# A change to a kernel

A Trainium2 kernel in raw Bass. Each change is traced through the code before it is run; then its result is given, and at the end why.

## The inputs

From the reference program:

~~~python
D_MODEL = 1024
BATCH = 1
SEQ = 256
DEPTH = 1
DEC_BATCH = 1
DEC_SEQ = 1024
PAST_LEN = 256
GRID_W = 64
N_HEADS = 8
HEAD_DIM = 64
V_DIM = 2 * HEAD_DIM
ATTN_WIDTH = N_HEADS * V_DIM
D_HYENA = D_MODEL // 2
HYENA_ORDER = 2
FILTER_EMB = 33
FILTER_HIDDEN = 64
D_FF = 4 * D_MODEL
ROPE_THETA = 10000.0
EPS = 1e-6
Q_BLOCK = 128
DECAY_TARGET = 1e-2
FAST_DECAY_PCT = 0.3
SLOW_DECAY_PCT = 1.5
Q_COLS = N_HEADS * 2 * HEAD_DIM
K_COLS = N_HEADS * 2 * HEAD_DIM
V_COLS = N_HEADS * V_DIM
HY_COLS = 3 * D_HYENA
GATE_COLS = 2 * D_MODEL
IN_COLS = Q_COLS + K_COLS + V_COLS + HY_COLS + GATE_COLS
SPLITS = (Q_COLS, Q_COLS + K_COLS, Q_COLS + K_COLS + V_COLS, Q_COLS + K_COLS + V_COLS + HY_COLS)
kernel_name = "diff_hyena_prefix_dit_step"
~~~

## The kernel

This version passes the check below. Parts that the changes do not touch are left out, as marked.

~~~python
from contextlib import ExitStack, contextmanager
import math
import numpy as np
import concourse.bass as bass
from concourse import mybir
F32 = mybir.dt.float32
F32R = mybir.dt.float32r
ALU = mybir.AluOpType
ACT = mybir.ActivationFunctionType
AX = mybir.AxisListType
P = 128
D = 1024
KD = D // P
CTX, LAT, PAST = 256, 1024, 256
T = CTX + LAT
# ... lines 16 to 30 left out
FIRST_ADA = 2 * KD
# ... lines 32 to 36 left out
    def sb(self, name, shape, dt=F32):
        return self.ctx.enter_context(self.nc.sbuf_tensor(f"{self.name}_{name}", shape, dt))
    def bank(self, name):
        return self.ctx.enter_context(self.nc.psum_tensor(f"{self.name}_{name}", [P, 512], F32))
    def sem(self, name):
        self.sems.append(self.nc.alloc_semaphore(name=f"{self.name}_{name}"))
        return self.sems[-1]
# ... lines 44 to 57 left out
def stage_consts(nc, g):
    LAM_INIT = 0.8 - 0.6 * math.exp(0.0)
    with stage(nc, "cst") as st:
        loaded, cleared, made, sig, done, lam_mm, lam_e = (
            st.sem(n) for n in ("loaded", "cleared", "made", "sig", "done", "lam_mm", "lam_e"))
        raw = st.sb("cond", [P, KD, 2])
# ... lines 64 to 67 left out
        bank = st.bank("b")
# ... lines 69 to 95 left out
        def _(dve):
            n = [0]
            def step(ins):
# ... lines 99 to 158 left out
        st.sem(n) for n in ("squared", "summed", "token_sums", "var_done", "std_done", "rstd_done", "diag_done",
                            "spread", "xn_done", "hf_done", "hi_done", "lo_done"))
# ... lines 161 to 189 left out
        mm = pe.matmul(b.p_sum[:, t:t + 1], b.acc[:, t * P:(t + 1) * P], g.ones[:, 0:1], start=True, stop=True)
    mm.then_inc(b.token_sums, 1)
    pe.wait_ge(b.diag_done, 1)
    for c, (at, n) in enumerate(CHUNKS):
# ... lines 194 to 202 left out
        for c, (at, n) in enumerate(CHUNKS):
# ... lines 204 to 206 left out
        for s, (at, n) in enumerate(SEGS):
# ... lines 208 to 221 left out
def products(pe, out, w_hi, w_lo, x_hi, x_lo, first, last):
    pe.matmul(out, w_hi, x_hi, start=first, stop=False)
    pe.matmul(out, w_hi, x_lo, start=False, stop=False)
    return pe.matmul(out, w_lo, x_hi, start=False, stop=last)
def stage_project(nc, g, h_hi, h_lo):
# ... lines 227 to 229 left out
    with stage(nc, "prj") as st:
        raw = [st.sb(f"raw{s}", [P, KD, P]) for s in range(2)]
# ... lines 232 to 236 left out
        bank = [st.bank(f"b{i}") for i in range(BANKS)]
# ... lines 238 to 241 left out
        raw_in = [st.sem(f"raw_in{s}") for s in range(2)]
# ... lines 243 to 249 left out
        def _(sp):
            def load(n, s):
                sp.dma_start(raw[s][:], g.d["w_proj"][n]).then_inc(raw_in[s], 16)
            def load_ada(n, s):
                sp.dma_start(wa[s][:], g.d["w_adaT"][n]).then_inc(wa_in[s], 16)
            def store(n, s):
                sp.wait_ge(evac, n * NC + NC + BANKS)
                sp.dma_start(g.projT[n], ob[s][:]).then_inc(stored[s], 16)
# ... lines 258 to 344 left out
def stage_values(nc, g, h_hi, h_lo):
    NB = D // 512
# ... lines 347 to 349 left out
    with stage(nc, "val") as st:
        raw = [st.sb(f"raw{j}", [P, KD // 2, 512]) for j in range(2)]
# ... lines 352 to 354 left out
        bank = [st.bank(f"b{i}") for i in range(4)]
        raw_in = [st.sem(f"raw_in{j}") for j in range(2)]
# ... lines 357 to 365 left out
        def _(sp):
            def load(n, j):
                rows = slice(j * (KD // 2), (j + 1) * (KD // 2))
                sp.dma_start(raw[j][:], g.d["w_v"][n, :, rows, :]).then_inc(raw_in[j], 16)
# ... lines 370 to 487 left out
def stage_attention(nc, g, o_all, l0_all):
    with stage(nc, "att") as st:
# ... lines 490 to 496 left out
        q_hi, q_lo = ([st.sb(f"q{x}{s}", [P, T], F32R) for s in range(2)] for x in ("hi", "lo"))
        k_hi, k_lo = ([st.sb(f"k{x}{s}", [P, KEYS], F32R) for s in range(2)] for x in ("hi", "lo"))
# ... lines 499 to 636 left out
        def _(act):
# ... lines 638 to 645 left out
            def move(i, u, r):
# ... lines 647 to 650 left out
                act.activation(aT[u % 2][:, at:at + nb], bank_a[:, 0:nb * P], ACT.Copy).then_inc(moved_a, 1)
            def split_head(i, s, first):
# ... lines 653 to 655 left out
                act.activation(q_hi[s][:], q_raw[s][:], ACT.Copy).then_inc(split, 1)
                act.wait_ge(rotated, 2 * (2 * i + s) + 2)
                act.activation(k_hi[s][:], k_raw[s][:], ACT.Copy).then_inc(split, 1)
            def output(i, u):
                act.wait_ge(pv, i * PAIR + u + 1)
                act.activation(o_all[:, bass.ds(i * PAIR + u, 1), :].rearrange("p u e -> p (u e)"), bank_b[:, 0:VD],
                               ACT.Copy).then_inc(o_out, 1)
# ... lines 663 to 686 left out
        def _(dve):
# ... lines 688 to 730 left out
            dve.tensor_tensor(q_lo[0][:], q_raw[0][:], q_hi[0][:], ALU.subtract).then_inc(q0_split, 1)
# ... lines 732 to 737 left out
def stage_attn_norm(nc, g, o_all, l0_all):
# ... lines 739 to 742 left out
    with stage(nc, "an") as st:
# ... lines 744 to 747 left out
        squared, summed, small, stdd, scaled, turned, out = (
            st.sem(n) for n in ("squared", "summed", "small", "stdd", "scaled", "turned", "out"))
# ... lines 750 to 774 left out
        def _(dve):
# ... lines 776 to 786 left out
            for n in range(N):
                m = dve.tensor_scalar(o_all[:, n], o_all[:, n], scale[:, n:n + 1], VD ** 0.5, ALU.mult, ALU.mult)
                if n % G == G - 1:
                    m.then_inc(scaled, 1)
        @block.tensor
        def _(pe):
            for n in range(NG):
                pe.wait_ge(scaled, n + 1)
# ... lines 795 to 797 left out
                    mm = pe.transpose(banks[n % 4][:, j * P:(j + 1) * P], o_all[:, n * G + j], g.ident[:])
                mm.then_inc(turned, 1)
LAT_FT, CTX_FT = LAT // P, CTX // P
FTILES = LAT_FT + CTX_FT
# ... lines 802 to 807 stand in the diff
FWD_U = 2 * LAT_FT + 1
INV_U = 4 * HALF_T[0] + 1
TWO_PI_HI = 6.28125
TWO_PI_LO = 2 * math.pi - TWO_PI_HI
ROUND = 1.5 * 2.0 ** 23
PI_F = 3.1415925
def even_tile(j):
    return j < LAT_FT // 2 if j < LAT_FT else j - LAT_FT < CTX_FT // 2
# ... lines 816 to 819 left out
def stage_filter_net(nc, g, h_hi, h_lo, w3_hi, w3_lo):
# ... lines 821 to 823 left out
    with stage(nc, "net") as st:
# ... lines 825 to 829 left out
        bank = [st.bank(f"b{i}") for i in range(len(MLP_CH))]
        loaded, mlp_mm, mlp, hs, w3s, fix = (st.sem(x) for x in ("loaded", "mlp_mm", "mlp", "hs", "w3s", "fix"))
        block = st.block()
        @block.sync
        def _(sp):
            for dst, src in ((emb[:], g.d["emb"]), (w1[:], g.d["filt_w1"]), (w2[:], g.d["filt_w2"]),
                             (vec[:], g.d["filt_vec"]), (w3[:], g.d["filt_w3"])):
                sp.dma_start(dst, src).then_inc(loaded, 16)
        @block.tensor
        def _(pe):
            pe.wait_ge(loaded, 16 * LOADS)
# ... lines 841 to 848 left out
        def _(act):
            act.wait_ge(loaded, 16 * LOADS)
            act.activation(w3_hi[:], w3[:], ACT.Copy).then_inc(w3s, 1)
# ... lines 852 to 855 left out
            act.activation(h_hi[:], h[:], ACT.Copy).then_inc(hs, 1)
        @block.gpsimd
        def _(pool):
            pool.wait_ge(w3s, 1)
            pool.tensor_tensor(w3_lo[:], w3[:], w3_hi[:], ALU.subtract).then_inc(w3s, 1)
            pool.wait_ge(w3s, 2)
        @block.vector
        def _(dve):
            dve.wait_ge(loaded, 16 * LOADS)
# ... lines 865 to 884 left out
            dve.tensor_tensor(h_lo[:], h[:], h_hi[:], ALU.subtract).then_inc(hs, 1)
            dve.wait_ge(hs, 2)
def stage_filters(nc, g, h_hi, h_lo, w3_hi, w3_lo):
    NB = 3
    UN = filter_units()
    with stage(nc, "flt") as st:
        decay = st.sb("decay", [P, 2 * HT, CH])
        wf = st.sb("wf", [P, FTILES])
        cb = st.sb("cb", [P, 2, CH])
        t = st.sb("t", [P, 4, CH])
        eo = [st.sb(f"eo{s}", [P, 5, CH]) for s in range(2)]
        wa = [st.sb(f"wa{s}", [P, KD, P]) for s in range(2)]
        pm = st.bank("mod")[:, 0:FIRST_ADA * 2].rearrange("p (u s) -> p u s", s=2)
# ... lines 898 to 915 stand in the diff
        EARLY = {8: 0, 15: 1}
        ADA_BY_PAIR = [2, 2, 2, 2, 2, 0, 0, 2, 2, 2]
        assert sum(ADA_BY_PAIR) == FIRST_ADA
        PAIRS = HALF_T[0] + HALF_T[1]
# ... lines 920 to 942 left out
        def _(sp):
            def load_ada(n):
                if n >= 2:
                    sp.wait_ge(ada_mm, n - 1)
                sp.dma_start(wa[n % 2][:], g.d["w_ada"][n]).then_inc(ada_in[n % 2], 16)
            first_order = sum(ADA_BY_PAIR[:PAIRS])
            sp.dma_start(decay[:], g.d["decay"]).then_inc(loaded, 16)
# ... lines 950 to 970 stand in the diff
                for n in range(sum(ADA_BY_PAIR[:k]), sum(ADA_BY_PAIR[:k + 1])):
                    pe.wait_ge(ada_in[n % 2], 16 * (n // 2 + 1))
                    for kk in range(KD):
                        mm = pe.matmul(pm[:, n, :], wa[n % 2][:, kk], g.silu[:, kk], start=(kk == 0),
                                       stop=(kk == KD - 1))
                    mm.then_inc(ada_mm, 1)
            def taps_of(o, p):
                k = o * PAIRS + p
                if k:
                    pe.wait_ge(mixed, k)
                for i in range(4):
                    tile = 2 * p + i // 2
                    mm = products(pe, bank[i][:], h_hi[:, tile * P:(tile + 1) * P], h_lo[:, tile * P:(tile + 1) * P],
                                  w3_hi[:, i % 2, o], w3_lo[:, i % 2, o], True, True)
                mm.then_inc(taps, 1)
            for o in range(2):
                for p in range(len(EARLY) if o else 0, PAIRS):
                    taps_of(o, p)
                    modulation(o * PAIRS + p)
                for u, (j, c) in enumerate(UN):
# ... lines 991 to 1013 stand in the diff
                if k:
                    act.wait_ge(mixed, k)
                for i in range(2):
                    a = act.activation(cb[:, i], bank[2 * i + 1][:], ACT.Copy)
                a.then_inc(copied, 1)
            def split(o, p):
                k = o * PAIRS + p
                act.wait_ge(made, k + 1)
                for i, x in enumerate(slots(p)):
                    act.activation(x_hi[:, x], eo[k % 2][:, i], ACT.Copy).then_inc(split_hi, 1)
            for o in range(2):
                if o:
                    act.wait_ge(spec_mm, len(UN))
                    split(1, 0)
                else:
                    copy(0, 0)
                for p in range(o, PAIRS):
# ... lines 1031 to 1042 stand in the diff
                pool.dma_start(g.spec[o, j, :, c, :], ob[m % OB][:]).then_inc(stored[m % OB], 16)
            for o in range(2):
                for p in range(PAIRS):
                    for i, x in enumerate(slots(p)):
                        pool.wait_ge(split_hi, o * SLOTS[PAIRS] + SLOTS[p] + i + 1)
                        pool.tensor_tensor(x_lo[:, x], eo[(o * PAIRS + p) % 2][:, i], x_hi[:, x], ALU.subtract
# ... lines 1049 to 1061 stand in the diff
        def _(dve):
            dve.wait_ge(loaded, 16 * LOADS)
            done = [0]
            def step(ins):
                ins.then_inc(step_done, 1)
                done[0] += 1
                dve.wait_ge(step_done, done[0])
            def pair(o, p):
                k = o * PAIRS + p
                eo_k = eo[k % 2]
                if k >= 2:
                    dve.wait_ge(split_lo, slots_before(k - 1))
                dve.wait_ge(copied, k + 1)
# ... lines 1075 to 1077 left out
                a.then_inc(mixed, 1)
                dve.wait_ge(mixed, k + 1)
# ... lines 1080 to 1095 left out
                dve.sem_inc(made, 1)
            for o in range(2):
                for p in range(len(EARLY) if o else 0, PAIRS):
                    pair(o, p)
                for u, (j, c) in enumerate(UN):
# ... lines 1101 to 1103 left out
                    dve.wait_ge(spec_mm, m + 1)
                    if m >= OB:
                        dve.wait_ge(stored[m % OB], 16 * (m // OB))
                    dve.tensor_scalar(ob[m % OB][:], bank[4 + m % NB][:], wf[:, j:j + 1], None, ALU.mult
                                      ).then_inc(scaled, 1)
            dve.wait_ge(ada_mm, FIRST_ADA)
            for s in range(2):
                a = dve.tensor_tensor(g.mod[:, 0:FIRST_ADA, s], pm[:, :, s], g.bada[:, 0:FIRST_ADA], ALU.add)
            a.then_inc(mod_done, 1)
            dve.wait_ge(mod_done, 1)
# ... lines 1114 to 1123 left out
def stage_turn(nc, g, z):
    with stage(nc, "tu") as st:
        conv = st.sb("conv", [P, 2 * CHT, T])
        x1 = st.sb("x1", [P, 2, HT, CH])
        bank = [st.bank(f"b{i}") for i in range(4)]
# ... lines 1129 to 1133 left out
        def _(sp):
# ... lines 1135 to 1140 left out
            sp.wait_ge(x1_out, 16 * HT)
# ... lines 1142 to 1154 left out
        def _(act):
            for n, (src, tile, mirror) in enumerate(JOBS):
                act.wait_ge(turned, n + 1)
                dst = x1[:, mirror, tile] if src else z[mirror][:, tile]
                act.activation(dst, bank[n % 4][:], ACT.Copy).then_inc(moved, 1)
# ... lines 1160 to 1162 left out
NU = FWD_U + INV_U
def runs_after_unit(m):
    o, u = divmod(m, NU)
    if u < FWD_U - 1:
        n = u + 1
    elif u == FWD_U - 1:
        n = FWD_RUNS
    elif u < NU - 1:
        n = FWD_RUNS + u - FWD_U + 1
# ... lines 1172 to 1201 stand in the diff
        def spectra(j):
# ... lines 1203 to 1218 stand in the diff
                for j in range(FTILES):
                    if j in (0, LAT_FT):
                        pe.wait_ge(fold_lo, o * HT + (HT if j else HALF_T[0]))
                    n = o * FTILES + j
                    if n >= 2:
                        pe.wait_ge(fwd_read, n - 1)
                    for c in range(2):
                        hi, lo = (e_hi, e_lo) if even_tile(j) == (c == 0) else (o_hi, o_lo)
                        if j < LAT_FT:
                            unit, at, tiles = 2 * j + c, 0, range(HALF_T[0])
# ... lines 1229 to 1238 stand in the diff
                    if n >= 2:
                        pe.wait_ge(q_read, n - 1)
                    for q in range(2):
                        for half in range(2):
                            hi, lo = (gs_hi, gs_lo) if half else (gc_hi, gc_lo)
                            odd = half ^ q
                            if i < HALF_T[0]:
                                unit, at = FWD_U + 4 * i + 2 * q + half, 0
                                tiles = range(LAT_FT // 2 * odd, LAT_FT // 2 * (odd + 1))
# ... lines 1248 to 1268 stand in the diff
                act.activation(o_hi[:, n % HT], scr[n % 2][:, 1], ACT.Copy).then_inc(fold_hi, 1)
            def split_product(n):
                j = n % FTILES
# ... lines 1272 to 1302 stand in the diff
                    act.activation(p_sb[n % 2][:], bank[4 + 2 * (n % 2)][:], ACT.Copy).then_inc(p_copied, 1)
                if o == 0:
                    split_fold(2 * HT - 1)
        @block.gpsimd
        def _(pool):
            def load_spec(n):
                o, j = divmod(n, FTILES)
                if n >= 2:
                    pool.wait_ge(fwd_read, n - 1)
                pool.dma_start(spec[n % 2][:, 0:spectra(j)], g.spec[o, j, :, 0:spectra(j), :]
# ... lines 1313 to 1330 stand in the diff
                    pool.wait_ge(bias_in, 16)
                pool.wait_ge(g_lo, 2 * (o + 1) * FTILES)
                for i in range(HT):
                    n = o * HT + i
                    if i >= 2:
# ... lines 1336 to 1346 stand in the diff
            def step(ins):
                ins.then_inc(step_sem, 1)
                n_steps[0] += 1
                dve.wait_ge(step_sem, n_steps[0])
            def fold(n):
                if n >= 2:
                    dve.wait_ge(fold_lo, n - 1)
# ... lines 1354 to 1381 stand in the diff
                    dve.tensor_tensor(w[:, 1], s[:], sp_[:, 1], ALU.mult)
                    dve.tensor_tensor(w[:, 2], s[:], sp_[:, SPEC - 1 if spectra(j) == SPEC else 0], ALU.mult)
                    dve.tensor_tensor(w[:, 3], c[:], sp_[:, 1], ALU.mult).then_inc(fwd_read, 1)
# ... lines 1385 to 1398 stand in the diff
                        dve.wait_ge(gate_in[i % 2], 16 * (i // 2 + 1))
                    dve.tensor_tensor(z[0][:, i], p_sb[n % 2][:], q[:], ALU.add)
                    dve.tensor_tensor(z[1][:, i], p_sb[n % 2][:], q[:], ALU.subtract).then_inc(q_read, 1)
                    dve.wait_ge(q_read, n + 1)
                    for h in range(2):
                        a = dve.tensor_tensor(z[h][:, i], z[h][:, i], scr[n % 2][:, 2 + h], ALU.add)
                    if o == 0:
                        step(a)
                        for h in range(2):
                            a = dve.tensor_tensor(z[h][:, i], z[h][:, i], gate[i % 2][:, h], ALU.mult)
                    a.then_inc(zdone, 1)
# ... lines 1410 to 1417 stand in the diff
        x2 = st.sb("x2", [P, CHT, T])
        o = st.sb("o", [P, CHT, T])
        bank = [st.bank(f"b{i}") for i in range(4)]
        x_in, turned, gated, stored = (st.sem(x) for x in ("x_in", "turned", "gated", "stored"))
        LAT_JOBS = 2 * HALF_T[0]
# ... lines 1423 to 1450 left out
def stage_merge(nc, g):
    K = HEADS + CHT
    with stage(nc, "mg") as st:
        o_raw = [st.sb(f"oraw{s}", [P, T]) for s in range(RAW)]
        o_hi, o_lo = (st.sb(x, [P, K, T], F32R) for x in ("ohi", "olo"))
        raw = [st.sb(f"raw{s}", [P, K, P]) for s in range(2)]
# ... lines 1457 to 1459 left out
        bank = [[st.bank(f"{x}{c}") for c in range(NC)] for x in "ah"]
        raw_in, gate_in, stored = ([st.sem(f"{n}{s}") for s in range(2)] for n in ("raw_in", "gate_in", "stored"))
        o_in = [st.sem(f"o_in{s}") for s in range(RAW)]
        hi_done, lo_done, o_h, o_l, sig, mm, gated, summed = (
            st.sem(x) for x in ("hi_done", "lo_done", "oh_h", "oh_l", "sig", "mm", "gated", "summed"))
        block = st.block()
        @block.sync
        def _(sp):
            def load_w(n, s):
                sp.dma_start(raw[s][:], g.d["w_br"][n]).then_inc(raw_in[s], 16)
# ... lines 1470 to 1494 left out
        def _(act):
            def weights(n):
                s = n % 2
                act.wait_ge(raw_in[s], 16 * (n // 2 + 1))
                if n >= 2:
                    act.wait_ge(mm, NC * (n - 1))
                act.activation(w_hi[s][:], raw[s][:], ACT.Copy).then_inc(hi_done, 1)
# ... lines 1502 to 1506 left out
            for k in range(K):
                act.wait_ge(o_in[k % RAW], 16 * (k // RAW + 1))
                act.activation(o_hi[:, k], o_raw[k % RAW][:], ACT.Copy).then_inc(o_h, 1)
# ... lines 1510 to 1516 left out
        def _(pool):
            def weights(n):
                pool.wait_ge(hi_done, n + 1)
                pool.tensor_tensor(w_lo[n % 2][:], raw[n % 2][:], w_hi[n % 2][:], ALU.subtract).then_inc(lo_done, 1)
# ... lines 1521 to 1545 left out
        def _(dve):
            dve.wait_ge(hi_done, 1)
            dve.tensor_tensor(w_lo[0][:], raw[0][:], w_hi[0][:], ALU.subtract).then_inc(lo_done, 1)
            for k in range(K):
                dve.wait_ge(o_h, k + 1)
                dve.tensor_tensor(o_lo[:, k], o_raw[k % RAW][:], o_hi[:, k], ALU.subtract).then_inc(o_l, 1)
# ... lines 1552 to 1559 left out
def stage_out(nc, g, x1):
    with stage(nc, "ou") as st:
        m_raw = [st.sb(f"mraw{s}", [P, T]) for s in range(RAW)]
        m_hi, m_lo = (st.sb(x, [P, KD, T], F32R) for x in ("mhi", "mlo"))
        raw = [st.sb(f"raw{s}", [P, KD, P]) for s in range(2)]
        w_hi = [st.sb(f"whi{s}", [P, KD, P], F32R) for s in range(2)]
        w_lo = [st.sb(f"wlo{s}", [P, KD, P], F32R) for s in range(2)]
        bank = [st.bank(f"b{i}") for i in range(BANKS)]
        raw_in = [st.sem(f"raw_in{s}") for s in range(2)]
        m_in = [st.sem(f"m_in{s}") for s in range(RAW)]
        x_in, hi_done, lo_done, m_h, m_l, mm, added = (
            st.sem(x) for x in ("x_in", "hi_done", "lo_done", "m_h", "m_l", "mm", "added"))
# ... lines 1572 to 1658 left out
def stage_mlp(nc, g, x1, h_hi, h_lo):
    GT = 4
# ... lines 1661 to 1669 left out
    with stage(nc, "ml") as st:
        raw = [st.sb(f"raw{s}", [P, KD, P]) for s in range(2)]
# ... lines 1672 to 1676 left out
        bank = [st.bank(f"b{i}") for i in range(BANKS)]
        raw_in = [st.sem(f"raw_in{s}") for s in range(2)]
        hi_done, lo_done, mm, relu, squared, u_h, u_l, added = (
            st.sem(x) for x in ("hi_done", "lo_done", "mm", "relu", "squared", "u_h", "u_l", "added"))
        block = st.block()
        @block.sync
        def _(sp):
            def load(n, s):
                sp.dma_start(raw[s][:], g.d["w_mlp"][n]).then_inc(raw_in[s], 16)
# ... lines 1686 to 1741 left out
        def _(pe):
# ... lines 1743 to 1749 left out
            with pe.Fori(0, GROUPS) as i:
                for k in range(U):
                    s = k % 2
                    pe.wait_ge(lo_done, i * U + k + 1)
                    for n in range(1 if k < UP_U else PER_DOWN):
                        for c, (at, m) in enumerate(CHUNKS):
                            o = k * NC + c if k < UP_U else UP_O + ((k - UP_U) * PER_DOWN + n) * NC + c
                            free(i, o)
                            if k < UP_U:
                                ops = [(kk, h_hi[:, kk, at:at + m], h_lo[:, kk, at:at + m]) for kk in range(KD)]
                            else:
                                if k == UP_U and n == 0:
                                    pe.wait_ge(u_l, i * UP_O + (UP_U - 1) * NC + c + 1)
                                ops = [(n * GT + kk, u_hi[:, kk, at:at + m], u_lo[:, kk, at:at + m])
# ... lines 1764 to 1795 left out
def stage_final(nc, g, x1):
    with stage(nc, "fi") as st:
        nrm = norm_buffers(st)
        scaled, stored = st.sem("scaled"), st.sem("stored")
        block = st.block()
        @block.sync
        def _(sp):
            for k in range(KD):
                sp.wait_ge(scaled, k + 1)
# ... lines 1805 to 1813 left out
        def _(dve):
            norm_sum_dve(dve, g, nrm)
            dve.wait_ge(nrm.spread, 1)
            for k in range(KD):
# ... lines 1818 to 1821 left out
                m.then_inc(scaled, 1)
# ... lines 1823 to 1853 left out
            h_hi = hs.sb("hi", [P, KD, T], F32R)
            h_lo = hs.sb("lo", [P, KD, T], F32R)
# ... lines 1856 to 1873 left out
                h_hi = hs.sb("hi", [P, KD, T], F32R)
                h_lo = hs.sb("lo", [P, KD, T], F32R)
# ... lines 1876 to 1886 left out
    return np.ascontiguousarray(np.stack([u, d], axis=1)).reshape(-1, P, KD, P)
def head_order(w):
    return w.reshape(w.shape[:-1] + (-1, 2, 2, 16)).swapaxes(-3, -2).reshape(w.shape)
def rope_tables():
# ... lines 1891 to 1899 left out
    return {n: a.astype(np.float32) for n, a in t.items()}
# ... lines 1901 to 1904 left out
    return np.concatenate([even, np.arange(1, L, 2)])
def filter_times(L):
    if L == CTX:
        return np.arange(L)
# ... lines 1909 to 1914 stand in the diff
def filter_tables():
    out = []
    for j, c in filter_units():
        L, jj = (LAT, j) if j < LAT_FT else (CTX, j - LAT_FT)
        f = frequencies(L)[jj * P:(jj + 1) * P].astype(np.float64)
        t = np.arange(L // 2 if L == LAT else L, dtype=np.float64)
        ang = math.pi * t[:, None] * f[None, :] / L
        a = np.sin(ang) if c == 1 else np.cos(ang)
        if L == LAT and even_tile(j) and c != 1:
            a[0] = 1.0
        if L == LAT and not even_tile(j) and c == 1:
            a[0] = np.sin(math.pi * f / 2)
        if c == 2:
            a[:, 0] = np.where(t % 2 == 0, 1.0, -1.0)
        out.append(table_tiles(a))
    return np.stack(out).astype(np.float32)
def hyena_tables():
    def cs(L, times, freqs, sine):
        ang = math.pi * (times[:, None] + 0.5) * freqs[None, :] / L
        a = np.sin(ang) if sine else np.cos(ang)
        if sine and freqs[0] == 0:
            a[:, 0] = np.sin(math.pi * (times + 0.5))
        return a
    fl, fc = frequencies(LAT).astype(np.float64), frequencies(CTX).astype(np.float64)
    tl, tc = np.arange(LAT // 2, dtype=np.float64), np.arange(CTX // 2, dtype=np.float64)
    out = [table_tiles(cs(LAT, tl, fl[j * P:(j + 1) * P], c)) for j in range(LAT_FT) for c in range(2)]
    out.append(np.stack([cs(CTX, tc, fc[j * P:(j + 1) * P], c) for j in range(CTX_FT) for c in range(2)], axis=1))
    half = LAT // 2
    for i in range(HALF_T[0]):
        for q in range(2):
            for sine in range(2):
                odd = sine ^ q
                out.append(table_tiles(cs(LAT, tl[i * P:(i + 1) * P], fl[half * odd:half * (odd + 1)], sine).T))
    out.append(np.stack([cs(CTX, tc, fc[P * (s ^ q):P * (s ^ q) + P], s).T for q in range(2) for s in range(2)],
                        axis=1))
    return np.stack(out).astype(np.float32)
def filter_rows():
    embs, decays = [], []
    bands = (EMB - 1) // 2
    deltas = np.linspace(math.log(1e-2) / 0.3, math.log(1e-2) / 1.5, CH, dtype=np.float32).astype(np.float64)
    for L in (LAT, CTX):
        k = filter_times(L)
        t = np.linspace(0.0, 1.0, L, dtype=np.float32).astype(np.float64)[k]
        w = (np.float32(2.0 * math.pi) * np.arange(L, dtype=np.float32) / np.float32(L)).astype(np.float64)[k]
        f = np.linspace(1e-4, bands - 1, bands, dtype=np.float32).astype(np.float64)
        embs.append(np.concatenate([t[None], np.cos(f[:, None] * w), -np.sin(f[:, None] * w)]))
        decays.append(np.exp(-t[:, None] * np.abs(deltas)))
    wf = np.concatenate([np.full((P, LAT_FT), 1.0 / LAT), np.full((P, CTX_FT), 1.0 / CTX)], axis=1)
    wf[0, 0] *= 0.5
    wf[0, LAT_FT] *= 0.5
    decay = np.concatenate(decays).reshape(-1, P, CH).transpose(1, 0, 2)
    return {n: np.ascontiguousarray(a, dtype=np.float32)
            for n, a in (("emb", np.concatenate(embs, axis=1)), ("decay", decay), ("wf", wf))}
def lay_out(i):
# ... lines 1969 to 1971 left out
    a = {
# ... lines 1973 to 1976 left out
        "w_ada": units(i["w_ada"][0][:, :FIRST_ADA * P]),
        "w_adaT": np.ascontiguousarray(i["w_ada"][0][:, FIRST_ADA * P:].T).reshape(-1, P, D),
        "cond_rows": np.ascontiguousarray(np.broadcast_to(np.stack([i["c_ctx"], i["c"][0]]), (P, 2, D))),
        "w_proj": units(np.concatenate([head_order(w_in[:, :k_end]), w_in[:, v_end:]], axis=1)),
        **rope_tables(),
        "cache_kT": np.ascontiguousarray(head_order(i["cache_k"][0, 0]).reshape(PAST, HEADS, P).transpose(1, 2, 0)),
        "cache_v": np.ascontiguousarray(i["cache_v"][0, 0].reshape(PAST // P, P, HEADS, VD).transpose(2, 1, 0, 3)),
        "lam": np.concatenate([i["lam_q1"], i["lam_q2"], i["lam_k1"], i["lam_k2"]], axis=1),
# ... lines 1985 to 1991 stand in the diff
        "hy_bias": np.ascontiguousarray(np.broadcast_to(i["hy_bias"][0], (P, 2, CH))),
        "conv": np.ascontiguousarray(np.stack([*i["conv_w"][0], i["conv_b"][0]]).reshape(4, 3 * CHT, P)
                                     .transpose(2, 1, 0)),
        "subln": np.ascontiguousarray(i["attn_subln_g"].reshape(P, 1)),
        "w_v": np.ascontiguousarray(w_in[:, k_end:v_end].reshape(KD, P, D // 512, 512).transpose(2, 1, 0, 3)),
# ... lines 1997 to 2016 left out
~~~

## The check

Each version is built for the chip and then run in the instruction-level simulator with its race detector on. The run must end, and the outputs must be finite and agree with the reference within bounds. A version can fail by a data race, a semaphore race, a deadlock, NaN or inf, wrong values, a read of memory that it has not written, or a refusal by the build. The simulator fills memory that was never written with NaN and refuses most reads of bytes that still belong to an earlier tile.

## Change 1, to the kernel above

~~~diff
--- before.py
+++ after.py
@@ -802,6 +802,7 @@
 HALF_T = [LAT // 2 // P, CTX // 2 // P]
 HT = sum(HALF_T)
 KU = 4
+TAB_SLOTS = 5
 SPEC = 3
 FILT_LAT_U, FILT_CTX_U = 2 * LAT_FT + 1, 2 * CTX_FT + 1
 N_FILT_U = FILT_LAT_U + FILT_CTX_U
@@ -898,18 +899,15 @@
         NL = 4 * HALF_T[0] + 1
         NX = 4 * HALF_T[1]
         x_hi, x_lo = st.sb("xhi", [P, NL + NX, CH], F32R), st.sb("xlo", [P, NL + NX, CH], F32R)
-        raw = [st.sb(f"raw{s}", [P, KU, P]) for s in range(2)]
-        t_hi = [st.sb(f"thi{s}", [P, KU, P], F32R) for s in range(2)]
-        t_lo = [st.sb(f"tlo{s}", [P, KU, P], F32R) for s in range(2)]
+        tab = [st.sb(f"tab{s}", [P, 2, KU, P], F32R) for s in range(TAB_SLOTS)]
         OB = 4
         ob = [st.sb(f"ob{s}", [P, CH]) for s in range(OB)]
         bank = [st.bank(f"b{i}") for i in range(4 + NB)]
-        (loaded, taps, copied, mixed, split_hi, split_lo, tab_hi, tab_lo, spec_mm, scaled, step_done, made, ada_mm,
-         mod_done) = (st.sem(x) for x in (
-            "loaded", "taps", "copied", "mixed", "split_hi", "split_lo", "tab_hi", "tab_lo", "spec_mm", "scaled",
-            "step_done", "made", "ada_mm", "mod_done"))
+        (loaded, taps, copied, mixed, split_hi, split_lo, spec_mm, scaled, step_done, made, ada_mm, mod_done) = (
+            st.sem(x) for x in ("loaded", "taps", "copied", "mixed", "split_hi", "split_lo", "spec_mm", "scaled",
+                                "step_done", "made", "ada_mm", "mod_done"))
         ada_in = [st.sem(f"ada_in{s}") for s in range(2)]
-        raw_in = [st.sem(f"raw_in{s}") for s in range(2)]
+        tab_in = [st.sem(f"tab_in{s}") for s in range(TAB_SLOTS)]
         stored = [st.sem(f"stored{s}") for s in range(OB)]
         block = st.block()
         LOADS = 2
@@ -950,21 +948,11 @@
             sp.dma_start(wf[:], g.d["wf"]).then_inc(loaded, 16)
             for n in range(2):
                 load_ada(n)
-            total = 2 * len(UN)
-            for m in range(2):
-                sp.dma_start(raw[m][:], g.d["filt_tab"][m]).then_inc(raw_in[m], 16)
             for n in range(2, first_order):
                 load_ada(n)
-            for m in range(total):
-                if m == len(UN) - 2:
-                    for n in range(first_order, first_order + 2):
-                        load_ada(n)
-                if m == len(UN):
-                    for n in range(first_order + 2, FIRST_ADA):
-                        load_ada(n)
-                if m + 2 < total:
-                    sp.wait_ge(tab_lo, m + 1)
-                    sp.dma_start(raw[m % 2][:], g.d["filt_tab"][(m + 2) % len(UN)]).then_inc(raw_in[m % 2], 16)
+            sp.wait_ge(spec_mm, len(UN) - 2)
+            for n in range(first_order, FIRST_ADA):
+                load_ada(n)
         @block.tensor
         def _(pe):
             def modulation(k):
@@ -991,23 +979,19 @@
                     m = o * len(UN) + u
                     if o == 0 and u in EARLY:
                         taps_of(1, EARLY[u])
-                    pe.wait_ge(tab_lo, m + 1)
+                    pe.wait_ge(tab_in[m % TAB_SLOTS], 16 * (m // TAB_SLOTS + 1))
+                    t_hi, t_lo = (tab[m % TAB_SLOTS][:, h] for h in range(2))
                     if u == 0:
                         pe.wait_ge(split_lo, (o + 1) * SLOTS[PAIRS])
                     if m >= NB:
                         pe.wait_ge(scaled, m - NB + 1)
                     ops = operands(j, c)
                     for k, x in enumerate(ops):
-                        mm = products(pe, bank[4 + m % NB][:], t_hi[m % 2][:, k], t_lo[m % 2][:, k], x_hi[:, x],
-                                      x_lo[:, x], k == 0, k == len(ops) - 1)
+                        mm = products(pe, bank[4 + m % NB][:], t_hi[:, k], t_lo[:, k], x_hi[:, x], x_lo[:, x], k == 0,
+                                      k == len(ops) - 1)
                     mm.then_inc(spec_mm, 1)
         @block.scalar
         def _(act):
-            def table(m):
-                act.wait_ge(raw_in[m % 2], 16 * (m // 2 + 1))
-                if m >= 2:
-                    act.wait_ge(spec_mm, m - 1)
-                act.activation(t_hi[m % 2][:], raw[m % 2][:], ACT.Copy).then_inc(tab_hi, 1)
             def copy(o, p):
                 k = o * PAIRS + p
                 act.wait_ge(taps, k + 1)
@@ -1031,12 +1015,16 @@
                     if p + 1 < PAIRS and not (o and p + 1 < len(EARLY)):
                         copy(o, p + 1)
                     split(o, p)
-                for u in range(len(UN)):
-                    if o == 0 and u in EARLY:
+                for u in EARLY:
+                    if o == 0:
                         copy(1, EARLY[u])
-                    table(o * len(UN) + u)
         @block.gpsimd
         def _(pool):
+            total = 2 * len(UN)
+            def load_table(m):
+                pool.dma_start(tab[m % TAB_SLOTS][:], g.d["filt_tab"][m % len(UN)]).then_inc(tab_in[m % TAB_SLOTS], 16)
+            for m in range(TAB_SLOTS):
+                load_table(m)
             def store(m):
                 pool.wait_ge(scaled, m + 1)
                 o, (j, c) = m // len(UN), UN[m % len(UN)]
@@ -1049,13 +1037,10 @@
                                            ).then_inc(split_lo, 1)
                 for u in range(len(UN)):
                     m = o * len(UN) + u
-                    if m >= 2:
-                        store(m - 2)
-                    pool.wait_ge(tab_hi, m + 1)
-                    pool.tensor_tensor(t_lo[m % 2][:], raw[m % 2][:], t_hi[m % 2][:], ALU.subtract
-                                       ).then_inc(tab_lo, 1)
-            for m in range(2 * len(UN) - 2, 2 * len(UN)):
-                store(m)
+                    pool.wait_ge(spec_mm, m + 1)
+                    if m + TAB_SLOTS < total:
+                        load_table(m + TAB_SLOTS)
+                    store(m)
             for s in range(OB):
                 pool.wait_ge(stored[s], 16 * (2 * len(UN) // OB))
         @block.vector
@@ -1172,30 +1157,32 @@
     else:
         n = RUNS
     return o * RUNS + n
-def next_units(o, j=None, tile=None):
+def units_before(o, j=None, tile=None):
     if j is not None:
-        u = [2 * j, 2 * j + 1] if j < LAT_FT else [FWD_U - 1] if j == FTILES - 1 else []
+        u = [] if j in (0, FTILES - 1) else [2 * j - 2, 2 * j - 1]
+    elif tile == 0:
+        u = [FWD_U - 1]
     else:
-        u = [FWD_U + 4 * tile + k for k in range(4)] if tile < HALF_T[0] else [NU - 1]
-    return [m for m in (o * NU + x + 2 for x in u) if m < 2 * NU]
+        u = [FWD_U + 4 * tile - 4 + k for k in range(4)] if tile <= HALF_T[0] else []
+    if j == 0 and o:
+        u = [NU - 1 - NU]
+    return [o * NU + x for x in u]
 def stage_hyena(nc, g, z):
     with stage(nc, "hy") as st:
         e_hi, e_lo, o_hi, o_lo = (st.sb(x, [P, HT, CH], F32R) for x in ("ehi", "elo", "ohi", "olo"))
         gc_hi, gc_lo, gs_hi, gs_lo = (st.sb(x, [P, FTILES, CH], F32R) for x in ("gchi", "gclo", "gshi", "gslo"))
-        raw = [st.sb(f"raw{s}", [P, KU, P]) for s in range(2)]
-        t_hi = [st.sb(f"thi{s}", [P, KU, P], F32R) for s in range(2)]
-        t_lo = [st.sb(f"tlo{s}", [P, KU, P], F32R) for s in range(2)]
+        tab = [st.sb(f"tab{s}", [P, 2, KU, P], F32R) for s in range(TAB_SLOTS)]
         spec = [st.sb(f"spec{s}", [P, SPEC, CH]) for s in range(2)]
         scr = [st.sb(f"scr{s}", [P, 4, CH]) for s in range(2)]
         gate = [st.sb(f"gate{s}", [P, 2, CH]) for s in range(2)]
         p_sb = [st.sb(f"p{s}", [P, CH]) for s in range(2)]
         bias = st.sb("bias_b", [P, 2, CH])
         bank = [st.bank(f"b{i}") for i in range(8)]
-        names = ("bias_in", "runs", "tab_hi", "tab_lo", "folded", "fold_hi", "fold_lo", "fwd_read", "g_ready", "g_hi",
-                 "g_lo", "biased", "p_copied", "q_read", "zdone", "step")
-        (bias_in, runs, tab_hi, tab_lo, folded, fold_hi, fold_lo, fwd_read, g_ready, g_hi, g_lo, biased, p_copied,
-         q_read, zdone, step_sem) = (st.sem(x) for x in names)
-        raw_in = [st.sem(f"raw_in{s}") for s in range(2)]
+        names = ("bias_in", "runs", "folded", "fold_hi", "fold_lo", "fwd_read", "g_ready", "g_hi", "g_lo", "biased",
+                 "p_copied", "q_read", "zdone", "step")
+        (bias_in, runs, folded, fold_hi, fold_lo, fwd_read, g_ready, g_hi, g_lo, biased, p_copied, q_read, zdone,
+         step_sem) = (st.sem(x) for x in names)
+        tab_in = [st.sem(f"tab_in{s}") for s in range(TAB_SLOTS)]
         spec_in = [st.sem(f"spec_in{s}") for s in range(2)]
         gate_in = [st.sem(f"gate_in{s}") for s in range(2)]
         block = st.block()
@@ -1203,16 +1190,7 @@
             return SPEC if j in (0, LAT_FT) else 2
         @block.sync
         def _(sp):
-            def load(m):
-                sp.dma_start(raw[m % 2][:], g.d["hy_tab"][m % NU]).then_inc(raw_in[m % 2], 16)
             sp.dma_start(bias[:], g.d["hy_bias"]).then_inc(bias_in, 16)
-            for m in range(2):
-                load(m)
-            for o in range(2):
-                for m in [m for j in range(FTILES) for m in next_units(o, j=j)] + [
-                        m for i in range(HT) for m in next_units(o, tile=i)]:
-                    sp.wait_ge(tab_lo, m - 1)
-                    load(m)
         @block.tensor
         def _(pe):
             for o in range(2):
@@ -1229,10 +1207,11 @@
                         else:
                             unit, at, tiles = FWD_U - 1, 2 * (j - LAT_FT) + c, range(HALF_T[0], HT)
                         m = o * NU + unit
-                        pe.wait_ge(tab_lo, m + 1)
+                        pe.wait_ge(tab_in[m % TAB_SLOTS], 16 * (m // TAB_SLOTS + 1))
+                        t_hi, t_lo = (tab[m % TAB_SLOTS][:, h] for h in range(2))
                         for k, tile in enumerate(tiles):
-                            mm = products(pe, bank[2 * (n % 2) + c][:], t_hi[m % 2][:, at + k], t_lo[m % 2][:, at + k],
-                                          hi[:, tile], lo[:, tile], k == 0, k == len(tiles) - 1)
+                            mm = products(pe, bank[2 * (n % 2) + c][:], t_hi[:, at + k], t_lo[:, at + k], hi[:, tile],
+                                          lo[:, tile], k == 0, k == len(tiles) - 1)
                         mm.then_inc(runs, 1)
                 for i in range(HT):
                     n = o * HT + i
@@ -1248,21 +1227,17 @@
                             else:
                                 unit, at, tiles = NU - 1, 2 * q + half, range(LAT_FT + odd, LAT_FT + odd + 1)
                             m = o * NU + unit
-                            pe.wait_ge(tab_lo, m + 1)
+                            pe.wait_ge(tab_in[m % TAB_SLOTS], 16 * (m // TAB_SLOTS + 1))
+                            t_hi, t_lo = (tab[m % TAB_SLOTS][:, h] for h in range(2))
                             if q == 0 and half == 0 and i in (0, HALF_T[0]):
                                 pe.wait_ge(g_lo, 2 * (o * FTILES + (FTILES if i else LAT_FT)))
                             for k, tile in enumerate(tiles):
-                                mm = products(pe, bank[4 + 2 * (n % 2) + q][:], t_hi[m % 2][:, at + k],
-                                              t_lo[m % 2][:, at + k], hi[:, tile], lo[:, tile],
-                                              half == 0 and k == 0, half == 1 and k == len(tiles) - 1)
+                                mm = products(pe, bank[4 + 2 * (n % 2) + q][:], t_hi[:, at + k], t_lo[:, at + k],
+                                              hi[:, tile], lo[:, tile], half == 0 and k == 0,
+                                              half == 1 and k == len(tiles) - 1)
                             mm.then_inc(runs, 1)
         @block.scalar
         def _(act):
-            def table(m):
-                act.wait_ge(raw_in[m % 2], 16 * (m // 2 + 1))
-                if m >= 2:
-                    act.wait_ge(runs, runs_after_unit(m - 2))
-                act.activation(t_hi[m % 2][:], raw[m % 2][:], ACT.Copy).then_inc(tab_hi, 1)
             def split_fold(n):
                 act.wait_ge(folded, n + 1)
                 act.activation(e_hi[:, n % HT], scr[n % 2][:, 0], ACT.Copy).then_inc(fold_hi, 1)
@@ -1272,31 +1247,15 @@
                 act.wait_ge(g_ready, n + 1)
                 act.activation(gc_hi[:, j], scr[n % 2][:, 0], ACT.Copy).then_inc(g_hi, 1)
                 act.activation(gs_hi[:, j], scr[n % 2][:, 2], ACT.Copy).then_inc(g_hi, 1)
-            for i in range(2):
-                split_fold(i)
-            for m in range(2):
-                table(m)
-            for i in range(2, HT):
+            for i in range(HT):
                 split_fold(i)
             for o in range(2):
                 for j in range(FTILES):
-                    ahead = next_units(o, j=j)
-                    for m in ahead[:1]:
-                        table(m)
-                    if j:
-                        split_product(o * FTILES + j - 1)
-                    for m in ahead[1:]:
-                        table(m)
-                split_product((o + 1) * FTILES - 1)
+                    split_product(o * FTILES + j)
                 for i in range(HT):
-                    ahead = next_units(o, tile=i)
-                    if i < HT - 1:
-                        table(ahead.pop(0))
+                    n = o * HT + i
                     if o == 0 and i:
                         split_fold(HT + i - 1)
-                    for m in ahead:
-                        table(m)
-                    n = o * HT + i
                     act.wait_ge(runs, o * RUNS + FWD_RUNS + 4 * (i + 1))
                     if n >= 2:
                         act.wait_ge(q_read, n - 1)
@@ -1313,18 +1272,35 @@
                                ).then_inc(spec_in[n % 2], 16)
             def load_gate(i):
                 pool.dma_start(gate[i % 2][:], g.x1t[i]).then_inc(gate_in[i % 2], 16)
-            def table(m):
-                pool.wait_ge(tab_hi, m + 1)
-                pool.tensor_tensor(t_lo[m % 2][:], raw[m % 2][:], t_hi[m % 2][:], ALU.subtract).then_inc(tab_lo, 1)
+            def fold_low(n):
+                pool.wait_ge(fold_hi, 2 * n + 2)
+                pool.tensor_tensor(e_lo[:, n % HT], scr[n % 2][:, 0], e_hi[:, n % HT], ALU.subtract)
+                pool.tensor_tensor(o_lo[:, n % HT], scr[n % 2][:, 1], o_hi[:, n % HT], ALU.subtract
+                                   ).then_inc(fold_lo, 1)
+            def product_low(n):
+                j = n % FTILES
+                pool.wait_ge(g_hi, 2 * n + 2)
+                pool.tensor_tensor(gc_lo[:, j], scr[n % 2][:, 0], gc_hi[:, j], ALU.subtract).then_inc(g_lo, 1)
+                pool.tensor_tensor(gs_lo[:, j], scr[n % 2][:, 2], gs_hi[:, j], ALU.subtract).then_inc(g_lo, 1)
+            def load_table(m):
+                if m < 2 * NU:
+                    if m >= TAB_SLOTS:
+                        pool.wait_ge(runs, runs_after_unit(m - TAB_SLOTS))
+                    pool.dma_start(tab[m % TAB_SLOTS][:], g.d["hy_tab"][m % NU]).then_inc(tab_in[m % TAB_SLOTS], 16)
+            for m in range(2):
+                load_table(m)
             for m in range(2):
                 load_spec(m)
                 load_gate(m)
-            for m in range(2):
-                table(m)
+            for m in range(2, TAB_SLOTS):
+                load_table(m)
+            for i in range(HT):
+                fold_low(i)
             for o in range(2):
                 for j in range(FTILES):
-                    for m in next_units(o, j=j):
-                        table(m)
+                    for m in units_before(o, j=j):
+                        load_table(m + TAB_SLOTS)
+                    product_low(o * FTILES + j)
                     if o * FTILES + j + 2 < 2 * FTILES:
                         load_spec(o * FTILES + j + 2)
                 if o == 0:
@@ -1336,11 +1312,15 @@
                         pool.wait_ge(zdone, n - 1)
                         if o == 0:
                             load_gate(i)
+                    for m in units_before(o, tile=i):
+                        load_table(m + TAB_SLOTS)
                     for h in range(2):
                         m = pool.tensor_tensor(scr[n % 2][:, 2 + h], z[h][:, i], bias[:, o], ALU.mult)
                     m.then_inc(biased, 1)
-                    for m in next_units(o, tile=i):
-                        table(m)
+                    if o == 0 and i:
+                        fold_low(HT + i - 1)
+                if o == 0:
+                    fold_low(2 * HT - 1)
         @block.vector
         def _(dve):
             n_steps = [0]
@@ -1354,28 +1334,16 @@
                 i = n % HT
                 dve.tensor_tensor(scr[n % 2][:, 0], z[0][:, i], z[1][:, i], ALU.add)
                 dve.tensor_tensor(scr[n % 2][:, 1], z[0][:, i], z[1][:, i], ALU.subtract).then_inc(folded, 1)
-            def fold_low(n):
-                dve.wait_ge(fold_hi, 2 * n + 2)
-                dve.tensor_tensor(e_lo[:, n % HT], scr[n % 2][:, 0], e_hi[:, n % HT], ALU.subtract)
-                dve.tensor_tensor(o_lo[:, n % HT], scr[n % 2][:, 1], o_hi[:, n % HT], ALU.subtract
-                                  ).then_inc(fold_lo, 1)
-            def product_low(n):
-                j = n % FTILES
-                dve.wait_ge(g_hi, 2 * n + 2)
-                dve.tensor_tensor(gc_lo[:, j], scr[n % 2][:, 0], gc_hi[:, j], ALU.subtract).then_inc(g_lo, 1)
-                dve.tensor_tensor(gs_lo[:, j], scr[n % 2][:, 2], gs_hi[:, j], ALU.subtract).then_inc(g_lo, 1)
             for i in range(HT):
                 fold(i)
-                if i:
-                    fold_low(i - 1)
-            fold_low(HT - 1)
-            dve.wait_ge(fold_lo, HT)
             for o in range(2):
                 for j in range(FTILES):
                     n = o * FTILES + j
                     w, sp_, c, s = scr[n % 2], spec[n % 2], bank[2 * (n % 2)], bank[2 * (n % 2) + 1]
                     dve.wait_ge(runs, o * RUNS + 2 * j + 2)
                     dve.wait_ge(spec_in[n % 2], 16 * (n // 2 + 1))
+                    if j == 0:
+                        dve.wait_ge(fold_lo, (o + 1) * HT)
                     if n >= 2:
                         dve.wait_ge(g_lo, 2 * n - 2)
                     dve.tensor_tensor(w[:, 0], c[:], sp_[:, 0], ALU.mult)
@@ -1385,14 +1353,9 @@
                     dve.wait_ge(fwd_read, n + 1)
                     dve.tensor_tensor(w[:, 0], w[:, 0], w[:, 1], ALU.subtract)
                     dve.tensor_tensor(w[:, 2], w[:, 2], w[:, 3], ALU.add).then_inc(g_ready, 1)
-                    if j:
-                        product_low(n - 1)
-                product_low((o + 1) * FTILES - 1)
                 for i in range(HT):
                     n = o * HT + i
                     q = bank[4 + 2 * (n % 2) + 1]
-                    if o == 0 and i:
-                        fold_low(HT + i - 1)
                     dve.wait_ge(p_copied, n + 1)
                     dve.wait_ge(biased, n + 1)
                     if o == 0:
@@ -1410,8 +1373,6 @@
                     dve.wait_ge(zdone, n + 1)
                     if o == 0:
                         fold(HT + i)
-                if o == 0:
-                    fold_low(2 * HT - 1)
 def stage_hyena_out(nc, g, z):
     JOBS = [(m, tile) for tile in range(HT) for m in range(2)]
     with stage(nc, "ho") as st:
@@ -1909,6 +1870,13 @@
     F, M = np.arange(L // 2), L - np.arange(L // 2)
     M[0] = L // 2
     return np.stack([F.reshape(-1, P), M.reshape(-1, P)], axis=1).reshape(-1)
+def rounded(a):
+    b = a.view(np.uint32)
+    return ((b + 0x7FF + ((b >> 12) & 1)) & np.uint32(0xFFFFF000)).view(np.float32)
+def two_parts(a):
+    a = np.ascontiguousarray(a, dtype=np.float32)
+    hi = rounded(a)
+    return np.ascontiguousarray(np.stack([hi, rounded(a - hi)], axis=2))
 def table_tiles(a):
     t = a.reshape(-1, P, P).transpose(1, 0, 2)
     return np.concatenate([t, np.zeros((P, KU - t.shape[1], P))], axis=1)
@@ -1985,7 +1953,7 @@
         "w_br": units(np.concatenate([i["w_br_hy"][0], i["w_br_attn"][0]], axis=0)),
         "w_out": units(i["w_out"][0]),
         "w_mlp": mlp_units(i["w_up"][0], i["w_down"][0]),
-        **filter_rows(), "filt_tab": filter_tables(), "hy_tab": hyena_tables(),
+        **filter_rows(), "filt_tab": two_parts(filter_tables()), "hy_tab": two_parts(hyena_tables()),
         "filt_w1": i["filt_w1"][0], "filt_w2": i["filt_w2"][0],
         "filt_vec": np.ascontiguousarray(np.stack([i["filt_b1"][0], i["filt_b2"][0], i["filt_freq"][0]], axis=1)),
         "filt_w3": i["filt_w3"][0].reshape(HID, 2, 2, CH),
~~~

### Trace

1. Hunks in order.
   - `TAB_SLOTS = 5` is added.
   - Filters: `raw`, `t_hi`, `t_lo` (2 slots each) become five `tab` tiles `[P, 2, KU, P]` F32R with `tab_in[5]`; `tab_hi`, `tab_lo`, `raw_in` go. Filters: sync keeps the `decay`, `wf` and `w_ada` loads; PE waits on `tab_in`; ACT loses `table`; Pool loads tables and stores.
   - Hyena: `next_units` becomes `units_before`; the same tile swap; sync loads only the bias; PE waits on `tab_in`; ACT loses `table`; `fold_low` and `product_low` move from DVE to Pool, with `load_table`.
   - Host: `rounded`, `two_parts`; both table inputs gain an axis.

2. Host layout. `table_tiles` gives `[P, KU, P]` per unit and the stack gives `[U, P, KU, P]`. `np.stack([...], axis=2)` gives `[U, P, 2, KU, P]`, so `g.d["filt_tab"][m]` is `[P, 2, KU, P]`, equal to `tab`. The CTX entry stacks `[P, P]` parts on axis 1: `table_tiles(cs(...))` is `[P, 4, P]`, and the CTX one `np.stack` of four `[128, 128]` is `[P, 4, P]`. Shapes agree. `a.view(np.uint32)` gets a float32 array, which `ascontiguousarray` supplies; `a - hi` is a fresh array. The rounding adds 0x7FF plus the low kept bit and masks 12 bits: round to nearest even, 11 explicit mantissa bits kept. Adding a Python int to a uint32 array stays uint32; negative floats round in magnitude, without overflow for values up to 1.

3. Is the DMA a cast? The destination is F32R; the source dtype is that of the `g.d` declaration, in lines left out. The Trainium skill's DMA page says a float32r destination always casts, since the source is read as float32, and that a cast needs the GpSimd queue. Both `load_table` bodies use `pool.dma_start`, the queue that may cast. That closes legality, and explains why the loads left sync.

4. Space, filters: the old tables take 6 × 2048 = 12288 bytes per partition, the new 5 × 4096 = 20480, growth 8 KiB. Old total from printed tiles: `decay` 2·HT·CH with HT=5, CH=512: 20480; `t` 8192; `cb` 4096; `eo` 2 × 10240 = 20480; `wa` 8192; `x_hi`, `x_lo` with NL=17, NX=4: 2 × 21 × 2048 = 86016; `ob` 8192. That is 155648, plus 20480 = 176128, plus outer h and w3 tiles. `w3_hi[:, i, o]` is [HID, 2, 2, 512], 8192 each, 16384; `h_hi`, `h_lo` with 1280 columns give 10240. About 202752, below 208 KiB = 212992, before `wf` (40) and the constants `g` holds. `g.ident` 512, `g.silu` 64, `g.mod`, `g.bada` small. The margin is about 10 KiB; other residents of `g` are in lines left out.

5. Space, hyena: `e_*`/`o_*` 4 × 5 × 2048 = 40960; `gc`/`gs` 4 × 10 × 2048 = 81920; `tab` 20480; `spec` 2 × 6144 = 12288; `scr` 2 × 8192 = 16384; `gate` 8192; `p_sb` 4096; bias 4096. Sum 188416, plus `z`, two tiles of HT·CH·4 = 10240 each, 20480: 208896. The limit is about 212,800, leaving about 3,900 for `g`. In detail: `g.ident` [P, P] is 512 bytes; `ones` at least 4 bytes, at most 512 if square; `silu` KD × 2 × 4 = 64; `bada` and `mod` a few hundred each (48 × 4 = 192 and 384). `subln` is small. That sums near 1.7 KiB, which fits if nothing larger stays resident. Does `x1` or `o_all` persist? `stage_turn` sends `x1` to `g.x1t` in DRAM, and merge reloads `o_raw` per tile. The caller's lines are left out; the printed residents fit, narrowly.

6. Filter Pool loop. `load_table(0..4)` run first, then the `split_lo` work, then for each m: wait `spec_mm ≥ m+1`, load m+5 into slot m%5, `store(m)`. Slot m%5 was last read by unit m, complete at m+1. PE waits `16 * (m // 5 + 1)`; one load in flight per slot, since load m+5 follows unit m, which waited for load m. The `tab_in` counts are sound.

7. Does that loop deadlock? `store(m)` waits `scaled ≥ m+1`, and DVE scales m after `spec_mm ≥ m+1` and `stored[m % 4] ≥ 16·(m//4)`, with stores of earlier m already issued. PE needs `scaled ≥ m-2` for unit m. All point backwards. `len(UN)` = 17 + 5 = 22: total 44, and 44/4 = 11 stores per slot, so the final `16 * (2 * len(UN) // OB)` is right.

8. EARLY in filters: during order 0, PE at u=8 runs `taps_of(1, 0)`, k=5, waiting `mixed ≥ 5`; ACT does `copy(1, 0)` waiting `taps ≥ 6`, then `copy(1,1)`, waiting `taps ≥ 7` and `mixed ≥ 6`. PAIRS = HALF_T sum = 5. PE's u=15 `taps_of(1,1)` waits `mixed ≥ 6`. DVE must run `pair(1, 0)` among its units; the DVE lines at 1101 to 1103 are unchanged. Its `made` leads to `split(1, 0)`, which ACT runs after `spec_mm ≥ 22`, as before: x_hi is overwritten only after order 0's matmuls. `pair` k=6 waits `split_lo ≥ slots_before(5)`, which is order 0's. No new cycle.

9. Sync in filters: `sp.wait_ge(spec_mm, 20)`, then load_ada for n from 10 to 15; `first_order` = 2·5 = 10. `load_ada(n)` waits `ada_mm ≥ n-1`; for n=10, `ada_mm ≥ 9` comes in order 0. PE's `modulation(7)` needs n=10, 11 after `taps_of(1, 2)`. Order 1 pairs 2, 3, 4 take 2 each, 6 in all. Loads 10 and 11 have room; 12 follows matmul 11. Fine.

10. Hyena units: FWD_U = 17, INV_U = 17, NU = 34. `units_before(0, j=0)` is []; j=1 gives [0,1], then loads 5, 6; j=7 gives [12,13]; j=8 gives [14,15]; j=9 is FTILES-1, giving []. Tile 0 gives [16]; tile 1 gives [17..20]; tile 4 (== HALF_T[0]) gives [29..32]. Order 1, j=0: 34 + (33-34) = 33. Last: order 1 tile 4 gives up to 66, load 71 skipped by `m < 2 * NU`. Each of 5..67 appears once, ascending.

11. Does PE starve? Before Pool's tile 0 load of 21, PE has tables up to 20. Tile 1 needs 21..24. Pool at j=1 waits `runs_after_unit(0)` = 1 and (1) = 2, then `product_low(1)`. PE at j needs units 2j, 2j+1; when Pool is at j it has loaded up to 2j-1+5 = 2j+4. Pool blocks in `product_low(j)` on `g_hi`, needing PE's j only. At j=8, PE uses unit 16, loaded well before.

12. Inverse: tile i < 4 needs units up to 17+4i+3 = 20+4i, and tile 4 unit 33. Pool at tile i ≥ 1 loads 17+4i-4+5..., that is 18+4i to 21+4i, after waiting for units 13+4i to 16+4i, tile i-1's. Before that, tile i-1 needed up to 16+4i, and loads had reached 17+4i. PE proceeds. But does tile i-1's run depend on Pool's later work? PE tile n waits `q_read ≥ n-1`, so tile i-1 needs q_read ≥ i-2, which needs `biased ≥ i-2`, given before. Good. Pool waits `zdone ≥ n-1` for i ≥ 2, also earlier.

13. Pool's `fold_low(HT + i - 1)` stands after `biased` for tile i and waits `fold_hi ≥ 2(HT+i)`. Fold HT+i-1 follows DVE's tile i-1, whose `biased ≥ i` is given. ACT's `split_fold(HT+i-1)` precedes its tile i copy. `fold(n)` waits `fold_lo ≥ n-1`, i.e. fold n-2, done by Pool at tile i-1. No cycle.

14. Do scr planes collide? Pool writes planes 2, 3 of `scr[n % 2]` for bias while fold uses 0, 1 of the same tile. Products use 0..3. Tile 0's bias writes follow `pool.wait_ge(g_lo, 2*(o+1)*FTILES)`. g_lo is now Pool's own, and complete. Order 1, j=0: DVE writes `w[:, 0]` after the new `fold_lo ≥ 10` wait, which covers folds 8 and 9; planes 2, 3 were read by DVE's own z adds, followed by zdone. At o=0, j=0 `fold_lo ≥ 5` guards folds 3, 4. DVE's bias planes from order 0 were drained by `zdone`.

15. Removed `dve.wait_ge(fold_lo, HT)`: replaced at j==0. Initial `fold(n)` waits for n ≥ 2 `fold_lo ≥ n-1`; Pool runs `fold_low` from the start after loads that do not block on compute (the first five tables, spec with n<2, gates). Fold increments only on the second subtraction: do two Pool instructions on one queue complete in order? GpSimd is listed as strict FIFO per core, each core doing its share in order, so the second's completion implies the first's; `fold_hi` on ACT likewise had per-instruction increments.

16. e_hi, o_hi overwrite in order 0 inverse: PE forward of order 0 finished long before. e_lo writes by Pool come after `g_lo` complete, i.e. all forward runs read. ACT's g_hi for order 1 overwrite gc read by order 0 inverse: `g_ready` follows order 1 forward runs on PE, in order after the inverse. Pool's gc_lo follows g_hi.

17. `load_table` in hyena waits `runs_after_unit(m-5)`. For unit 16 it returns FWD_RUNS (20), covering both CTX tiles' reads. For unit 33 it returns RUNS. For u=15: n=16; correct. For inverse u=17: 20+1. Good.

18. End of the hyena stage: the last Pool op is bias; all `tab_in` loads are consumed by PE. The loads of `spec` wait `fwd_read`, with load j+2 after `product_low(j)`. DVE j+2 needs g_lo ≥ 2n-2, given first. Fine. PSUM banks are unchanged.

19. Accuracy: three products of hi/lo stay; 12-bit hi plus a 12-bit lo covers the value, close to the former split. The products remain `hi·hi + hi·lo + lo·hi`, so the bounds should hold.

20. Weighing: semaphores, rotations and dependencies close. The riskiest new access is the reload of `tab[m % TAB_SLOTS]`, closed by `pool.wait_ge(runs, runs_after_unit(m - TAB_SLOTS))`; the largest remaining risk is hyena's SBUF total, with about 4 KiB left for residents not all printed. The forecast is that the version passes.

Verdict before the run: it passes the check (chance of passing: 77 in 100).

### Result

The version passed the check. It also gave the right result on a Trainium2 chip.

## Why change 1 passed

A near version failed with a data race:

~~~text
RaceCondition: Single-core race (core 0)
WRITE(hy_scr0) without proper synchronization with prior op READ(hy_scr0) which is Pool instruction #250, but this WRITE is only synchronized with Pool instructions through #249.
Prior Instruction I-4606 :  PL TensorTensor wait:S[hy_fold_hi]>=10 out=[dt.float32r@hy_elo_set+2048:[[2560, 128], [1, 512]]] in=[dt.float32@hy_scr0_set:[[2048, 128], [1, 512]], dt.float32r@hy_ehi_set+2048:[[2560, 128], [1, 512]]] op=AluOpType.subtract 
[cut]
~~~

From that version to this one:

~~~diff
--- before.py
+++ after.py
@@ -1343,4 +1343,6 @@
                     dve.wait_ge(runs, o * RUNS + 2 * j + 2)
                     dve.wait_ge(spec_in[n % 2], 16 * (n // 2 + 1))
+                    if j == 0:
+                        dve.wait_ge(fold_lo, (o + 1) * HT)
                     if n >= 2:
                         dve.wait_ge(g_lo, 2 * n - 2)
~~~

The tight place is `scr`. The change moves `fold_low` to Pool, so DVE's product writes can overtake Pool's reads of the same planes. The new `if j == 0: dve.wait_ge(fold_lo, (o + 1) * HT)` keeps them apart.

The near version lacks only that wait. The blamed Pool read waits `hy_fold_hi >= 10` and has output offset 2048 = 4·512, so it is `fold_low(4)`, reading `scr[0]`. The message cuts off the writer; likely it is DVE's `dve.tensor_tensor(w[:, 0], c[:], sp_[:, 0], ALU.mult)` at o=0, j=0.

DVE did wait on `runs`, but PE starts j=0 after `fold_lo` reaches `o * HT + HALF_T[0]` = 4, which covers folds 0 to 3. Fold 4 is awaited by PE only at `LAT_FT`. That agrees with synchronization ending at Pool #249.

In the earlier kernel DVE ran `fold_low` itself and then `dve.wait_ge(fold_lo, HT)`.

In order 1 the wait for 10 also matters: at n=11, `g_lo >= 20` is met by `product_low(9)`, which Pool issues before `fold_low(9)` reads `scr[1]` (not run without the wait).

The rule, engines ordered only by semaphores, is the Trainium skill's architecture page; the pair comes from message and code.

The trace in hindsight. Step 14 decided it, with step 15: they tie the new j == 0 wait to folds 3 and 4, then 8 and 9, and note that it replaces the removed `fold_lo` wait. Neither singles out that PE's own wait already covers folds 3 and 8, so that only 4 and 9 were exposed. Steps 4 and 5 rested on unprinted residents of `g`, step 8 on the unprinted DVE lines and `slots_before`, step 17 on the unprinted value of `FWD_RUNS`, and step 3 on the unprinted source dtype. The pass settles the space doubt and the accepted DMA for this build; it leaves open how many bytes were spare.

To carry over. When the readers of a rotating scratch tile move to another engine, compute for the next writer which index its indirect waits really reach; here PE's wait for 4 of 5 folds left the last one to a direct wait.
